# A change to a kernel

A Trainium2 kernel in raw Bass. Each change is traced through the code before it is run; then its result is given, and at the end why.

## The inputs

From the reference program:

~~~python
D_MODEL = 1024
BATCH = 1
SEQ = 256
DEPTH = 4
N_MIXERS = 3
HEAD_DIM = 64
N_HEADS = 12
MIX_WIDTH = N_HEADS * HEAD_DIM
N_MEM = 256
N_MEM_HEADS = 4
MEM_WIDTH = N_MEM_HEADS * HEAD_DIM
ROPE_DIM = HEAD_DIM // 4
ROPE_THETA = 500000.0
POS_OFFSET_RANGE = 8192
IDX_HEADS = 8
IDX_DIM = 64
TOPK_MAX = 256
QBLOCK_A = 64
DIL_PAIRS = ((128, 1), (512, 4), (2048, 16))
B_GROUP_HEADS = 4
B_V_DIM = MIX_WIDTH // B_GROUP_HEADS
MOBA_BLOCK = 256
MOBA_TOPK = 3
QBLOCK_C = 16
D_FF = -(-8 * D_MODEL // (3 * 256)) * 256
ALPHA = (2 * DEPTH) ** 0.25
BETA = (8 * DEPTH) ** -0.25
LN_EPS = 1e-5
WIDTH_A = 3 * MIX_WIDTH + IDX_HEADS * IDX_DIM + IDX_HEADS + IDX_DIM + MEM_WIDTH
WIDTH_BC = 3 * MIX_WIDTH + MEM_WIDTH
DEPTH_2 = 2
RW_HEADS = 8
RW_HEAD = 64
RW_DIM = RW_HEADS * RW_HEAD
RW_LORA_W = 64
RW_LORA_A = 64
RW_LORA_G = 128
RW_SPLITS = [RW_DIM, 2 * RW_DIM, 3 * RW_DIM, 3 * RW_DIM + RW_LORA_W,
             3 * RW_DIM + RW_LORA_W + RW_LORA_A]
SG_GROUPS = 4
SG_CHUNK = 128
def setup_inputs(seed=0):
    out = dict(first_inputs(seed))
    for name, value in second_inputs(seed + 1).items():
        if name != "x":
            out[name + "_2"] = value
    return out
def setup_inputs(seed=0):
    import zlib
    import numpy as np
    out = dict(_drawn_inputs(seed))
    spreads = {}
    factors = {'mem_ln_g': 8.0,
     'mem_ln_b': 5.239,
     'idx_kn_g': 6.04,
     'idx_kn_b': 8.0,
     'rw_w2_2': 8.0,
     'rw_a0_2': 2.786,
     'rw_k_k_2': 6.945,
     'rw_k_a_2': 4.851,
     'rw_gn_g_2': 8.0,
     'rw_gn_b_2': 8.0,
     'sg_ln_g_2': 8.0,
     'sg_ln_b_2': 8.0,
     'mla_q_norm_2': 8.0,
     'mla_kv_norm_2': 8.0,
     'moe_b_group_2': 8.0,
     'moe_b_expert_2': 8.0}
    for name, (base, spread) in spreads.items():
        noise = np.random.default_rng([zlib.crc32(name.encode()), seed]).standard_normal(out[name].shape)
        drawn = base * np.exp(spread * noise) if base else spread * noise
        out[name] = jnp.asarray(drawn.astype(out[name].dtype))
    for name, factor in factors.items():
        out[name] = (out[name] * factor).astype(out[name].dtype)
    return out
~~~

## The kernel

This version passes the check below. Parts that the changes do not touch are left out, as marked.

~~~python
import math
from contextlib import ExitStack, contextmanager
import numpy as np
import concourse.bass as bass
from concourse import mybir
ALU = mybir.AluOpType
ACT = mybir.ActivationFunctionType
AX = mybir.AxisListType
F32 = mybir.dt.float32
I32 = mybir.dt.int32
U32 = mybir.dt.uint32
P = 128
D = 1024
SEQ = 256
NT = SEQ // P
# ... lines 16 to 35 left out
RW_HEADS, RW_DIM = 8, 512
# ... lines 37 to 40 left out
AB_IN = RW_SHIFT + 1024
MLA_HEADS = 16
MLA_IN = 256 + 256 + 32
RMS_EPS = 1e-6
# ... lines 45 to 51 left out
RING = 12
# ... lines 53 to 64 left out
AB_LORA = (1536, 256)
AB_KEYS, AB_QUERIES, AB_VALUES = (512, 512), (0, 512), (1024, 512)
AB_MIXED = (AB_LORA, AB_KEYS, AB_QUERIES, AB_VALUES)
# ... lines 68 to 78 left out
    lo = ROUTER_CONST + CONST_AT[name][0] - CONST_AT["numbers"][0]
    return slice(lo, lo + CONST_AT[name][1])
def shape_constants():
    c = np.zeros((P, CONST_WIDTH), np.float32)
    def put(name, a):
        at, n = CONST_AT[name]
# ... lines 85 to 95 left out
    strict, upto = same & (row < col), same & (row <= col)
# ... lines 97 to 112 left out
    def __init__(self, sem, ahead=0):
        self.sem = sem
# ... lines 115 to 118 left out
    def next(self, k=1):
        self.n += k
        return self.value()
# ... lines 122 to 143 left out
def build(nc, A, out):
    ctx = ExitStack()
    with ctx:
        def sem(name):
            return ctx.enter_context(nc.semaphore(name))
        def psum(name, banks):
            return ctx.enter_context(nc.psum_tensor(name, [P, banks, 512], F32))
        ring = ctx.enter_context(nc.sbuf_tensor("ring", [P, RING, SLOT], F32))
        x = ctx.enter_context(nc.sbuf_tensor("x", [P, NT, D], F32))
        ident = ctx.enter_context(nc.sbuf_tensor("ident", [P, P], F32))
# ... lines 154 to 160 left out
        def at(offset, *dims):
            n = math.prod(dims)
            assert offset + n <= ARENA, (offset, dims)
            v = arena[:, offset:offset + n]
            if len(dims) == 1:
                return v
            names = "abcde"[:len(dims)]
            return v.rearrange(f"p ({' '.join(names)}) -> p {' '.join(names)}",
                               **dict(zip(names, dims)))
# ... lines 170 to 172 left out
        PROJ = 6144
# ... lines 174 to 221 left out
        gated = at(PAIR + 4096, NT, P)
        moe_sum = at(2048, NT, D)
        moe_x = at(PAIR + 4352, NT, 2, 4, P)
        p_ab = at(PROJ, NT, AB_IN)
# ... lines 226 to 232 stand in the diff
        rw_WT = at(RW + 12288, 4, P)
        rw_state = at(RW + 12800, 4, 64)
        rw_decay = at(RW + 13056, NT, 4, 2)
        stat8 = at(RW + 13072, NT, 8)
        rw_bonus = at(RW + 13088, NT, 8)
        rw_zero = at(RW + 13104, P)
# ... lines 239 to 245 stand in the diff
        loraT = at(2560, NT, 2, P)
        sg_square = at(3072, 512)
        mla_v = at(PROJ, NT, MLA_HEADS * 64)
        mlaT = at(PROJ + 2048, 25, SEQ)
# ... lines 250 to 275 left out
        lin = psum("lin", 4)
        trp = psum("trp", 2)
        sco = psum("sco", 2)
        slot_full = [sem(f"slot_full{s}") for s in range(RING)]
        slots_used = sem("slots_used")
        x_loaded, input_loaded = sem("x_loaded"), sem("input_loaded")
        proj_done = sem("proj_done")
# ... lines 283 to 305 left out
        rest_hidden = [sem(f"rest_hidden{n}") for n in range(SECOND_LAYERS)]
        rest_output = [sem(f"rest_output{n}") for n in range(SECOND_LAYERS)]
        rest_added = [sem(f"rest_added{n}") for n in range(SECOND_LAYERS)]
        gm_full, gm_done = sem("gm_full"), sem("gm_done")
        vec_for_pe, vec_for_act = sem("vec_for_pe"), sem("vec_for_act")
        act_for_pe, act_for_vec = sem("act_for_pe"), sem("act_for_vec")
        pe_for_act, pe_for_vec = sem("pe_for_act"), sem("pe_for_vec")
        shift_loaded = [sem(f"shift_loaded{n}") for n in range(len(AB_MIXED))]
# ... lines 314 to 319 stand in the diff
        pool_step = sem("pool_step")
        out_written = sem("out_written")
        def kind_of(layer):
            return layer % 3
# ... lines 324 to 338 left out
        block = ctx.enter_context(nc.Block())
        @block.sync
        def _(sp):
            free = Tally(slots_used, ahead=RING)
            place = [0]
# ... lines 344 to 349 left out
            def load(s, lo, hi, src):
# ... lines 351 to 353 left out
                sp.dma_start(dst, src).then_inc(slot_full[s], 16)
# ... lines 355 to 363 left out
            def load_units_out(w):
                def halves(s, u, c):
# ... lines 366 to 426 left out
            def const(name):
# ... lines 428 to 525 left out
        def _(pe):
            full = [Tally(s) for s in slot_full]
            place = [0]
# ... lines 529 to 542 left out
            t_vec, t_act = Tally(vec_for_pe), Tally(act_for_pe)
# ... lines 544 to 555 left out
            def mm(o, lhsT, rhs, start=True, stop=True):
                return nc.tensor.matmul(o, lhsT, rhs, start=start, stop=stop)
# ... lines 558 to 586 left out
            def linear_by_tile(srcT, K, widths, between, told_apart=False):
# ... lines 588 to 590 left out
                for i, n in enumerate(widths):
                    pair = 2 * (lin_items[0] % 2)
# ... lines 593 to 613 left out
            def linear_chunk(srcT, K, n, after_each=None):
                kt = K // P
                per = min(4, kt)
                pair = 2 * (lin_items[0] % 2)
# ... lines 618 to 634 left out
            def next_memory_kv(between):
                even_lin()
                pair = 2 * (lin_items[0] % 2)
# ... lines 638 to 649 left out
            def transposes(pieces, free_slots=0):
                b = tr_items[0] % 2
                tr_items[0] += 1
                if t_tr.due():
                    pe.wait_ge(tr_done, t_tr.value())
                for j, src in enumerate(pieces):
                    ins = nc.tensor.transpose(trp[0:src.free_size(), b, j * P:(j + 1) * P], src, ident[:, :])
                    if j == len(pieces) - 1:
                        ins.then_inc(tr_full, 1)
                    elif free_slots:
                        ins.then_inc(slots_used, 1)
                        free_slots -= 1
                assert not free_slots
# ... lines 663 to 671 left out
            def await_transposes():
                pe.wait_ge(tr_done, tr_items[0])
# ... lines 674 to 684 left out
            def attend(units):
                def values(h):
# ... lines 687 to 710 left out
            def attend_pairs(pairs, between=None, banks_free=None):
# ... lines 712 to 739 left out
                def values(i):
# ... lines 741 to 797 left out
            def unit_values(u, banks, proj):
                pe.wait_ge(unit_PT_done, 2 * u + 2)
                flat = banks.rearrange("p a b -> p (a b)")
# ... lines 801 to 808 left out
            def ffn():
# ... lines 810 to 849 left out
                last.then_inc(pe_for_vec, 1)
# ... lines 851 to 856 left out
            def linear_columns(srcT, chunks, between=None):
                for c in range(chunks):
                    pair = 2 * (lin_items[0] % 2)
                    lin_items[0] += 1
                    if t_proj.due():
                        pe.wait_ge(proj_done, t_proj.value())
# ... lines 863 to 874 left out
            def mixer_ab():
                def held_chunk(n, per, t, w):
                    if t_proj.due():
                        pe.wait_ge(proj_done, t_proj.value())
                    lin_items[0] += 1
                    if not w:
                        w += [ring[:, slot(), 0:per * n].rearrange("p (k n) -> p k n", k=per) for _ in range(KD // per)]
                    for k in range(KD):
                        last = mm(lin[:, t, 0:n], xT[:, k, t * P:(t + 1) * P], w[k // per][:, k % per, :], start=k == 0, stop=k == KD - 1)
                    last.then_inc(lin_full, 1)
                even_lin()
                linear_by_tile(xT, D, (512, 512), lambda: x_columns(1, 1), True)
                s = place[0] % RING
                hold(5)
                pe.wait_ge(vec_for_pe, t_vec.next())
                transposes([ring[:, s, 1024 + g * P:1024 + (g + 1) * P] for g in range(SG_GROUPS)], 2)
                lora = slot(5)
                hold(1)
                hold(3)
                w = []
                for t in range(NT):
                    held_chunk(256, KD, t, w)
# ... lines 897 to 946 stand in the diff
                    await_transposes()
                    if t == 1:
                        pe.wait_ge(y_read, t)
                    for h in range(RW_HEADS):
                        r = slice(64 * (h % 2), 64 * (h % 2) + 64)
                        if t_gm.due():
                            pe.wait_ge(gm_done, t_gm.value())
                        queries = rwT[r, h // 2, 0:2, :].rearrange("p a b -> p (a b)")
                        mm(sco[:, h % 2, 0:2 * P], rwT[r, h // 2, 2, :], queries)
# ... lines 956 to 962 stand in the diff
                        mm(lin[:, 2, c], rw_G[:, h, 2 * P:3 * P], v[:, c])
                    for h in range(RW_HEADS):
# ... lines 965 to 985 stand in the diff
                        last = mm(lin[64 * (h % 2):64 * (h % 2) + 64, 0, h // 2 * P:(h // 2 + 1) * P], rw_kk[:, t, 64 * h:64 * h + 64], rw_XT[:, h, :])
                    last.then_inc(pe_for_act, 1)
                    zero, finite = rw_zero[0:1, :], ring[0:1, const, 0:256]
                    for o in range(2):
                        mm(lin[:, 2 + o, 0:256], zero, finite, stop=False)
                    for h in range(RW_HEADS):
                        mm(lin[:, 2 + h % 2, h // 2 * 64:h // 2 * 64 + 64], rw_XT[:, h, :], rw_Z[:, 64 * h:64 * h + 64], start=False, stop=False)
                    pe.wait_ge(act_for_pe, t_act.next())
                    for half in range(2):
                        rs = slice(64 * half, 64 * half + 64)
                        head_rows = [slice(64 * (h % 2), 64 * (h % 2) + 64) for h in range(RW_HEADS)]
                        pe.wait_ge(vec_for_pe, t_vec.next())
# ... lines 998 to 1008 left out
                        pe.wait_ge(act_for_pe, t_act.next())
# ... lines 1010 to 1012 left out
                        last.then_inc(pe_for_vec, 1)
# ... lines 1014 to 1016 left out
                    last.then_inc(pe_for_vec, 1)
# ... lines 1018 to 1021 left out
                await_transposes()
                def last_rows():
                    pe.wait_ge(ya_done, 2)
                    transposes([p_ab[:, 1, b * P:(b + 1) * P] for b in range(4)], 2)
                    await_transposes()
                pe.wait_ge(y_read, NT)
                output_linear(mixT, 0, last_rows)
            def mla():
                def pair_of_banks():
                    pair = 2 * (lin_items[0] % 2)
# ... lines 1032 to 1035 left out
                def columns_of_heads(w, width, first, free_slots=0):
                    for c in range(2):
                        pair = pair_of_banks()
# ... lines 1039 to 1057 left out
                pair = pair_of_banks()
# ... lines 1059 to 1066 left out
                for c in range(2):
                    pair = pair_of_banks()
# ... lines 1069 to 1103 left out
            def moe(layer):
# ... lines 1105 to 1123 left out
                banks = [tr_items[0] % 2, 1 - tr_items[0] % 2]
# ... lines 1125 to 1348 left out
        def _(act):
# ... lines 1350 to 1353 left out
            t_vec, t_pe = Tally(vec_for_act), Tally(pe_for_act)
# ... lines 1355 to 1357 left out
            proj_items = [0]
# ... lines 1359 to 1363 left out
            def evacuate_chunks(K, chunks, dst):
                for lo, n in chunks:
                    act.wait_ge(slots_used, used.next(max(1, K // 512)))
                    pair = 2 * (lin_items[0] % 2)
# ... lines 1368 to 1465 left out
            def mixer_ab():
                even_lin()
                for lo, n in (AB_GATE, AB_UNIT):
                    act.wait_ge(lin_full, t_lin.next())
                    pair = 2 * (lin_items[0] % 2)
                    lin_items[0] += 1
                    proj_items[0] += 1
                    nc.scalar.activation(p_ab[:, :, lo:lo + n], lin[:, pair:pair + 2, 0:n], ACT.Gelu_apprx_tanh).then_inc(proj_done, 1)
                evacuate_transposes(wmT)
                def held_chunk(which, t):
                    lo, n = AB_MIXED[which]
                    act.wait_ge(lin_full, t_lin.next())
                    lin_items[0] += 1
                    proj_items[0] += 1
                    nc.scalar.activation(p_ab[:, t, lo:lo + n], lin[:, t, 0:n], ACT.Copy).then_inc(proj_done, 1)
                def shift(which):
                    lo, n = AB_MIXED[which]
                    dst = shifted[which]
                    act.wait_ge(proj_done, proj_items[0])
                    act.dma_start(dst[16:P, :, :], p_ab[15:P - 1, :, lo:lo + n]).then_inc(shift_loaded[which], 16)
                    act.dma_start(dst[1:16, :, :], p_ab[0:15, :, lo:lo + n]).then_inc(shift_loaded[which], 16)
                    act.dma_start(dst[0:1, 1, :], p_ab[P - 1:P, 0, lo:lo + n]).then_inc(shift_loaded[which], 16)
                held_chunk(0, 0)
                held_chunk(0, 1)
                shift(0)
                act.wait_ge(vec_for_act, t_vec.next())
                nc.scalar.activation(p_ab[:, :, 1536:1600], p_ab[:, :, 1536:1600], ACT.Tanh)
                nc.scalar.activation(p_ab[:, :, 1664:1792], p_ab[:, :, 1664:1792], ACT.Sigmoid).then_inc(act_for_pe, 1)
                held_chunk(1, 0)
# ... lines 1495 to 1528 stand in the diff
                    act.wait_ge(pe_for_act, t_pe.next())
                    nc.scalar.activation(rw_WT.rearrange("p a b -> p (a b)"), lin[:, 0, :], ACT.Copy).then_inc(act_for_pe, 1)
                    for half in range(2):
                        rs = slice(64 * half, 64 * half + 64)
                        act.wait_ge(pe_for_act, t_pe.next())
                        nc.scalar.activation(rw_SA[rs, :, :], lin[rs, 2:4, 0:256], ACT.Copy, scale=-1.0).then_inc(act_for_pe, 1)
# ... lines 1535 to 1538 left out
            def evacuate_columns(dst, chunks):
                for c in chunks:
                    act.wait_ge(slots_used, used.next(2))
                    pair = 2 * (lin_items[0] % 2)
                    lin_items[0] += 1
                    proj_items[0] += 1
                    nc.scalar.activation(dst[:, 4 * c:4 * c + 4, :].rearrange("p a b -> p (a b)"),
                                         lin[:, pair:pair + 2, :].rearrange("p a b -> p (a b)"), ACT.Copy).then_inc(proj_done, 1)
            def mla():
                def evacuate_full(dst, scale=1.0):
                    act.wait_ge(lin_full, t_lin.next())
                    pair = 2 * (lin_items[0] % 2)
# ... lines 1551 to 1555 left out
                    nc.scalar.activation(dst, src, ACT.Copy, scale=scale).then_inc(proj_done, 1)
# ... lines 1557 to 1578 left out
            def moe(layer):
# ... lines 1580 to 1589 left out
                banks = [tr_items[0] % 2, 1 - tr_items[0] % 2]
# ... lines 1591 to 1702 left out
        def _(pool):
# ... lines 1704 to 1707 left out
            with rounds(pool, ROOTS // 2, {asked: 2}):
                for b in range(2):
                    pool.wait_ge(root_asked, asked.next())
                    nc.gpsimd.tensor_tensor(root_out[:, b, :], root_in[:, b, :], root_power, ALU.pow).then_inc(root_done, 1)
        @block.vector
        def _(dve):
            used = Tally(slots_used)
            t_step = Tally(dve_step)
            t_proj = Tally(proj_done)
            t_act, t_pe = Tally(act_for_vec), Tally(pe_for_vec)
# ... lines 1718 to 1721 left out
            t_root = Tally(root_done)
            logit_items = [0]
            t_gm, t_gm_done = Tally(gm_full), Tally(gm_done)
            t_y = Tally(y_added)
# ... lines 1726 to 1732 stand in the diff
            place = [0]
            def passed(n, loads=1):
                for _ in range(n):
                    ring_fill[place[0] % RING] += 16 * loads
                    place[0] += 1
                used.skip(n)
            def own_slot(loads):
                s = place[0] % RING
                passed(1, loads)
                dve.wait_ge(slot_full[s], ring_fill[s])
                return s
            def ask_root(v, op, c, scale=None):
                b, n = root_items[0] % 2, v.shape[1]
                root_items[0] += 1
                if scale is None:
                    V.tensor_scalar(root_in[:, b, 0:n], v, c, None, op).then_inc(root_asked, 1)
                else:
                    V.tensor_scalar(root_in[:, b, 0:n], v, scale, c, ALU.mult, op).then_inc(root_asked, 1)
                return root_out[:, b, 0:n]
            def rsqrt(v, op, c):
                answer = ask_root(v, op, c)
                dve.wait_ge(root_done, t_root.next())
                return answer
            def normalise(rows, t, s, dst=None):
# ... lines 1757 to 1764 left out
                V.scalar_tensor_tensor(dst[:, t, :], rows[:, t, :], mean_var[:, t, 0:1], ring[:, s, 0:D], ALU.subtract, ALU.mult).then_inc(dve_step, 1)
                dve.wait_ge(dve_step, t_step.next())
                dve.wait_ge(root_done, t_root.next())
                V.scalar_tensor_tensor(dst[:, t, :], dst[:, t, :], rstd, ring[:, s, D:2 * D],
                                       ALU.mult, ALU.add).then_inc(ln_done, 1)
            def add_and_normalise(alpha):
                complete = used.n
                s = own_slot(2)
                for t in range(NT):
                    if t == 0:
                        dve.wait_ge(pe_for_vec, t_pe.next())
# ... lines 1776 to 1822 left out
            def store_unit(u, banks):
                flat = banks.rearrange("p a b -> p (a b)")
# ... lines 1825 to 1830 left out
            def attend_pairs(masks, blocks, between=None):
                base, count = pairs_done[0], len(masks)
                pairs_done[0] += count
                def maxima(i):
                    j, mask = base + i, masks[i]
# ... lines 1836 to 1903 left out
            def select_keys():
                for t in range(NT):
# ... lines 1906 to 1910 left out
                    V.tensor_scalar(dsa_mask[:, t, :], idx_score[:, t, :], TAKEN, 1.0, ALU.is_equal, ALU.subtract).then_inc(dve_step, 1)
# ... lines 1912 to 1919 left out
            def spread(v, n):
                return v.unsqueeze(2).to_broadcast([P, v.shape[1], n])
            def centre_and_scale(v, sq, n, eps):
# ... lines 1923 to 1928 left out
                V.tensor_tensor(v, v, spread(s, n), ALU.subtract).then_inc(dve_step, 1)
# ... lines 1930 to 1936 left out
                V.tensor_tensor(v, v, spread(rsqrt(s, ALU.add, eps), n), ALU.mult).then_inc(dve_step, 1)
                dve.wait_ge(dve_step, t_step.next())
            def mixer_ab():
                def settle(ins):
                    ins.then_inc(dve_step, 1)
                    dve.wait_ge(dve_step, t_step.next())
                def later_slot(loads):
# ... lines 1944 to 1951 stand in the diff
                sg = own_slot(5)
                lora, lora_filled = later_slot(5)
                mu, mu_filled = later_slot(1)
                p0, p0_filled = later_slot(3)
                passed(7)
                const, const_filled = later_slot(1)
                gn, gn_filled = later_slot(2)
                w0, a0 = [ring[:, lora, 1024 + 512 * n:1536 + 512 * n] for n in range(2)]
                k_k, k_a, r_k = [ring[:, p0, 512 * n:512 * n + 512] for n in range(3)]
                gn_g, gn_b = [ring[:, gn, 512 * n:512 * n + 512] for n in range(2)]
                groups = lambda v: v.rearrange("p (g d) -> p g d", g=SG_GROUPS)
                heads = lambda v: v.rearrange("p (h d) -> p h d", h=RW_HEADS)
                tiles = lambda v: v.unsqueeze(1).to_broadcast([P, NT, v.shape[1]])
                ws = groups(ring[:, sg, 1024:1536])
                V.tensor_tensor(ws, ws, ring[:, sg, 1540:1540 + P].unsqueeze(1).to_broadcast([P, SG_GROUPS, P]), ALU.mult).then_inc(vec_for_pe, 1)
                dve.wait_ge(proj_done, t_proj.next())
                for t in range(NT):
                    z = p_ab[:, t, 2304:2816]
                    centre_and_scale(groups(z), groups(sg_square), P, LN_EPS)
                    settle(V.tensor_tensor(z, z, ring[:, sg, 0:512], ALU.mult))
                    ins = V.tensor_tensor(z, z, ring[:, sg, 512:1024], ALU.add)
                    if t == 0:
                        settle(ins)
                ins.then_inc(vec_for_pe, 1)
# ... lines 1976 to 1982 stand in the diff
                dve.wait_ge(slot_full[mu], mu_filled)
                mixed(0).then_inc(vec_for_act, 1)
                dve.wait_ge(proj_done, t_proj.next())
                t_proj.skip(8)
                dve.wait_ge(pe_for_vec, t_pe.next())
                for t in range(NT):
                    for g in range(SG_GROUPS):
# ... lines 1990 to 2029 stand in the diff
                    y = heads(rw_y)
                    v = p_ab[:, t, 1024:1536]
                    s = stat8[:, 0, :]
                    settle(V.tensor_reduce(s, y, AX.X, ALU.add))
                    yield
                    settle(V.tensor_scalar(s, s, 1.0 / 64, None, ALU.mult))
                    settle(V.tensor_tensor(y, y, spread(s, 64), ALU.subtract))
                    yield
                    settle(V.tensor_tensor(rw_pexc, rw_y, rw_y, ALU.mult))
# ... lines 2039 to 2045 left out
                    settle(V.tensor_tensor(rw_tmp, rw_tmp, gn_b, ALU.add))
                    yield
                    dve.wait_ge(root_done, t_root.next())
                    settle(V.tensor_tensor(y, y, spread(answer, 64), ALU.mult))
                    yield
                    settle(V.tensor_tensor(rw_y, rw_y, gn_g, ALU.mult))
                    yield
                    settle(V.tensor_tensor(rw_y, rw_y, rw_tmp, ALU.add))
                    yield
                    V.tensor_tensor(p_ab[:, t, 0:512], rw_y, rw_g[:, t, :], ALU.mult).then_inc(ya_done, 1)
# ... lines 2056 to 2085 stand in the diff
                    for half in range(2):
                        dve.wait_ge(pe_for_vec, t_pe.next())
                        if t + half < 2:
                            settle(V.tensor_tensor(rw_state, rw_state, lin[:, 0, 0:256].rearrange("p (a d) -> p a d", a=4), ALU.add))
                            ins = V.tensor_tensor(rw_state, rw_state, rw_decay[:, t, :, half].unsqueeze(2).to_broadcast([P, 4, 64]), ALU.mult)
                            if half == 0:
                                ins.then_inc(vec_for_pe, 1)
                            else:
                                settle(ins)
                    dve.wait_ge(pe_for_vec, t_pe.next())
# ... lines 2096 to 2101 left out
                    rest = finish(t)
                for _ in rest:
                    pass
            def mla():
# ... lines 2106 to 2110 left out
                dve.wait_ge(proj_done, t_proj.next())
# ... lines 2112 to 2117 left out
                answers = [ask_root(squares[:, 2 * t:2 * t + 2], ALU.add, RMS_EPS, 1.0 / 256) for t in range(NT)]
                for t in range(NT):
                    dve.wait_ge(root_done, t_root.next())
# ... lines 2121 to 2123 left out
                ins.then_inc(vec_for_pe, 1)
                cos, sin = [rope2[:, 32 * n:32 * n + 32].rearrange("p (t f) -> p t f", t=NT) for n in range(2)]
                dve.wait_ge(proj_done, t_proj.next())
# ... lines 2127 to 2427 left out
~~~

## The check

Each version is built for the chip and then run in the instruction-level simulator with its race detector on. The run must end, and the outputs must be finite and agree with the reference within bounds. A version can fail by a data race, a semaphore race, a deadlock, NaN or inf, wrong values, a read of memory that it has not written, or a refusal by the build. The simulator fills memory that was never written with NaN and refuses most reads of bytes that still belong to an earlier tile.

## Change 1, to the kernel above

~~~diff
--- before.py
+++ after.py
@@ -226,7 +226,8 @@
         RW = PROJ + NT * AB_IN
         rwT = at(RW, 4, 4, P)
         rw_G = at(RW + 2048, RW_HEADS, 4 * P)
-        shifted = [at(RW + 2048, NT, 256)] + [at(RW + 2560 + 1024 * n, NT, 512) for n in range(2)] + [at(4096, NT, 512)]
+        shifted = [at(RW + 2048, NT, 256)] + [at(RW + 2560 + 1024 * n, NT, 512) for n in range(2)]
+        shifted_values = [at(4096, 512), at(RW + 12288, 512)]
         rw_kk, rw_b, rw_g = [at(RW + 6144 + 1024 * n, NT, 512) for n in range(3)]
         rw_a, rw_tmp, rw_lw, rw_e, rw_pinv, rw_pexc = [at(RW + 9216 + 512 * n, 512) for n in range(6)]
         rw_square = at(RW + 9216 + 512 * 3, NT, 512)
@@ -239,7 +240,9 @@
         rw_X = at(0, RW_HEADS, P)
         rw_XT = at(1024, RW_HEADS, P)
         rw_T1 = at(2048, RW_HEADS, P)
-        rw_BT = at(3072, RW_HEADS, P)
+        rw_BT = [at(3072, RW_HEADS, P), at(RW + 9216 + 512 * 2, RW_HEADS, P)]
+        rw_rate = [rw_lw, p_ab[:, 0, 1792:2304]]
+        rw_gain = [rw_a, p_ab[:, 1, 1792:2304]]
         rw_Z, rw_Y0, rw_y = [at(4096 + 512 * n, 512) for n in range(3)]
         rw_SA = at(4096 + 1536, 2, 256)
         wmT = at(2048, SG_GROUPS, P)
@@ -314,6 +317,7 @@
         lin_full = sem("lin_full")
         ya_done = sem("ya_done")
         exps_done = sem("exps_done")
+        units_gated, tile_ready = sem("units_gated"), sem("tile_ready")
         y_read = sem("y_read")
         dve_step = sem("dve_step")
         root_asked, root_done = sem("root_asked"), sem("root_done")
@@ -897,50 +901,47 @@
                 w = []
                 for t in range(NT):
                     held_chunk(512, 4, t, w)
-                await_transposes()
+                pe.wait_ge(act_for_pe, t_act.next())
+                transposes([p_ab[:, t, 1536 + b * P:1536 + (b + 1) * P] for t in range(NT) for b in range(2)])
                 pe.wait_ge(vec_for_pe, t_vec.next())
                 for t in range(NT):
                     for g in range(SG_GROUPS):
                         last = mm(sco[:, t, g * P:(g + 1) * P], wmT[:, g, :], p_ab[:, t, 2304 + g * P:2304 + (g + 1) * P])
                 last.then_inc(pe_for_vec, 1)
-                pe.wait_ge(act_for_pe, t_act.next())
-                transposes([p_ab[:, t, 1536 + b * P:1536 + (b + 1) * P] for t in range(NT) for b in range(2)])
                 await_transposes()
-                def decay_and_rate(t):
-                    mm(lin[:, 2, :], loraT[0:64, t, 0, :], ring[0:64, lora, 0:512])
-                    return mm(lin[:, 3, :], loraT[64:128, t, 0, :], ring[64:128, lora, 0:512])
-                decay_and_rate(0)
-                pe.wait_ge(vec_for_pe, t_vec.next())
+                for t, banks in ((0, lin[:, 2:4, :]), (1, trp[:, :, :])):
+                    mm(banks[:, 0, :], loraT[0:64, t, 0, :], ring[0:64, lora, 0:512])
+                    mm(banks[:, 1, :], loraT[64:128, t, 0, :], ring[64:128, lora, 0:512]).then_inc(pe_for_vec, 1)
+                pe.wait_ge(units_gated, 1)
                 for t in range(NT):
                     last = mm(sco[:, t, :], loraT[:, t, 1, :], ring[:, lora, 512:1024])
                 last.then_inc(pe_for_vec, 1)
-                w = []
+                w, values = [], []
                 held_chunk(512, 4, 0, w)
-                values = []
-                const = (place[0] + 2) % RING
+                const = (place[0] + 2 + 1) % RING
                 full_const = full[const]
                 def decays(t, freed):
                     upto, strict = ring[:, const, P:2 * P], ring[:, const, 0:P]
-                    ins = mm(lin[:, 3, :], upto, rw_lw)
+                    ins = mm(lin[:, 3, :], upto, rw_rate[t])
                     if freed:
                         ins.then_inc(slots_used, freed)
-                    mm(lin[:, 2, :], strict, rw_lw)
+                    mm(lin[:, 2, :], strict, rw_rate[t])
                     for pair in range(4):
-                        last = mm(sco[:, t, 2 * pair:2 * pair + 2], rw_lw[:, pair * P:(pair + 1) * P], ring[:, const, 10 * P:10 * P + 2])
+                        last = mm(sco[:, t, 2 * pair:2 * pair + 2], rw_rate[t][:, pair * P:(pair + 1) * P], ring[:, const, 10 * P:10 * P + 2])
                     last.then_inc(pe_for_act, 1)
                 pe.wait_ge(slot_full[const], full_const.n + 16)
                 pe.wait_ge(vec_for_pe, t_vec.next())
                 decays(0, 1)
                 held_chunk(512, 4, 1, w)
+                held_chunk(512, 4, 0, values)
                 pe.wait_ge(exps_done, 1)
-                decay_and_rate(1).then_inc(pe_for_vec, 1)
-                held_chunk(512, 4, 0, values)
-                pe.wait_ge(vec_for_pe, t_vec.next(2))
+                pe.wait_ge(vec_for_pe, t_vec.next())
                 decays(1, 0)
                 held_chunk(512, 4, 1, values)
                 hold(1)
                 hold(2)
                 for t in range(NT):
+                    pe.wait_ge(tile_ready, t + 1)
                     for pair in range(4):
                         c = slice(pair * P, (pair + 1) * P)
                         transposes([rw_kk[:, t, c], p_ab[:, t, c], rw_b[:, t, c], p_ab[:, t, 512 + pair * P:512 + (pair + 1) * P]])
@@ -956,7 +957,7 @@
                         mm(sco[:, h % 2, 2 * P:4 * P], rwT[r, h // 2, 3, :], queries).then_inc(gm_full, 1)
                     pe.wait_ge(gm_done, t_gm.n + 2)
                     if t == 0:
-                        pe.wait_ge(vec_for_pe, t_vec.next(2))
+                        pe.wait_ge(vec_for_pe, t_vec.next())
                     v = p_ab[:, t, 1024:1536]
                     for h in range(RW_HEADS):
                         c = slice(64 * h, 64 * h + 64)
@@ -965,21 +966,30 @@
                         c = slice(64 * h, 64 * h + 64)
                         last = mm(lin[:, 3, c], rw_G[:, h, 3 * P:4 * P], v[:, c])
                     last.then_inc(pe_for_act, 1)
-                    for level in range(6):
+                    halves = [range(4 * g, 4 * g + 4) for g in range(2)]
+                    for g in range(2):
+                        pe.wait_ge(vec_for_pe, t_vec.next())
+                        for h in halves[g]:
+                            last = nc.tensor.transpose(sco[:, g, h % 4 * P:(h % 4 + 1) * P], rw_BT[0][:, h, :], ident[:, :])
+                        last.then_inc(pe_for_vec, 1)
+                    for level in range(1, 6):
                         for g in range(2):
-                            pe.wait_ge(vec_for_pe, t_vec.next())
-                            for h in range(4 * g, 4 * g + 4):
-                                last = mm(lin[:, g, h % 4 * P:(h % 4 + 1) * P], rw_BT[:, h, :], rw_X[:, h, :])
-                                if t + level + h == 0:
+                            pe.wait_ge(vec_for_pe, t_vec.next(1 if level == 1 or g == 0 else 2))
+                            for h in halves[g]:
+                                last = mm(lin[:, g, h % 4 * P:(h % 4 + 1) * P], rw_BT[level % 2][:, h, :], rw_X[:, h, :])
+                                if t + h == 0 and level == 2:
                                     last.then_inc(slots_used, 10)
                             last.then_inc(pe_for_act, 1)
                         for g in range(2):
                             pe.wait_ge(act_for_pe, t_act.next())
-                            for h in range(4 * g, 4 * g + 4):
+                            if level > 1 and g == 1:
+                                pe.wait_ge(vec_for_pe, t_vec.next())
+                            if level < 5:
+                                for h in halves[g]:
+                                    last = mm(sco[:, g, h % 4 * P:(h % 4 + 1) * P], rw_XT[:, h, :], rw_T1[:, h, :])
+                                last.then_inc(pe_for_vec, 1)
+                            for h in halves[g]:
                                 last = mm(lin[:, 2 + g, h % 4 * P:(h % 4 + 1) * P], rw_T1[:, h, :], rw_XT[:, h, :])
-                            if level < 5:
-                                for h in range(4 * g, 4 * g + 4):
-                                    last = mm(sco[:, g, h % 4 * P:(h % 4 + 1) * P], rw_XT[:, h, :], rw_T1[:, h, :])
                             last.then_inc(pe_for_vec, 1)
                     pe.wait_ge(vec_for_pe, t_vec.next())
                     for h in range(RW_HEADS):
@@ -1495,34 +1505,45 @@
                 held_chunk(1, 1)
                 shift(1)
                 evacuate_transposes(loraT.rearrange("p t b q -> p (t b) q"))
-                def sigmoids():
+                def sigmoids(t):
                     act.wait_ge(vec_for_act, t_vec.next())
-                    nc.scalar.activation(rw_tmp, rw_tmp, ACT.Sigmoid)
-                    nc.scalar.activation(rw_a, rw_a, ACT.Sigmoid).then_inc(act_for_vec, 1)
+                    nc.scalar.activation(rw_rate[t], rw_rate[t], ACT.Sigmoid)
+                    nc.scalar.activation(rw_gain[t], rw_gain[t], ACT.Sigmoid).then_inc(act_for_vec, 1)
                 def exponents(t):
                     act.wait_ge(pe_for_act, t_pe.next())
+                    if t:
+                        act.wait_ge(tile_ready, t)
                     nc.scalar.activation(rw_e, lin[:, 3, :], ACT.Exp)
                     nc.scalar.activation(rw_pinv, lin[:, 3, :], ACT.Exp, scale=-1.0)
                     nc.scalar.activation(rw_pexc, lin[:, 2, :], ACT.Exp).then_inc(exps_done, 1)
                     nc.scalar.activation(rw_decay[:, t, :, :].rearrange("p a b -> p (a b)"), sco[:, t, 0:8], ACT.Exp).then_inc(act_for_vec, 1)
-                sigmoids()
+                def shift_values(t):
+                    lo, n = AB_VALUES
+                    act.wait_ge(proj_done, proj_items[0])
+                    act.dma_start(shifted_values[t][16:P, :], p_ab[15:P - 1, t, lo:lo + n]).then_inc(shift_loaded[3], 16)
+                    act.dma_start(shifted_values[t][1:16, :], p_ab[0:15, t, lo:lo + n]).then_inc(shift_loaded[3], 16)
+                    if t == 0:
+                        act.dma_start(shifted_values[1][0:1, :], p_ab[P - 1:P, 0, lo:lo + n]).then_inc(shift_loaded[3], 16)
+                for t in range(NT):
+                    sigmoids(t)
                 held_chunk(2, 0)
                 exponents(0)
                 held_chunk(2, 1)
                 shift(2)
-                sigmoids()
                 held_chunk(3, 0)
+                shift_values(0)
                 exponents(1)
                 held_chunk(3, 1)
-                shift(3)
                 used.skip(4 + 4 + 1 + 6 + 2)
                 for t in range(NT):
                     for pair in range(4):
                         evacuate_transposes(rwT[:, pair, :, :])
+                    if t == 0:
+                        shift_values(1)
                     act.wait_ge(pe_for_act, t_pe.next())
                     nc.scalar.activation(rw_Z, lin[:, 2, :], ACT.Copy)
                     nc.scalar.activation(rw_Y0, lin[:, 3, :], ACT.Copy)
-                    for level in range(6):
+                    for level in range(1, 6):
                         for g in range(2):
                             act.wait_ge(pe_for_act, t_pe.next())
                             nc.scalar.activation(rw_T1[:, 4 * g:4 * g + 4, :].rearrange("p h k -> p (h k)"), lin[:, g, :], ACT.Copy).then_inc(act_for_pe, 1)
@@ -1726,7 +1747,6 @@
             t_taken = Tally(y_taken)
             t_combined, t_selection = Tally(combined), Tally(selection_used)
             root_items = [0]
-            shifts = [0]
             pairs_done = [0]
             V = nc.vector
             ring_fill = [0] * RING
@@ -1944,8 +1964,9 @@
                     s = place[0] % RING
                     passed(1, loads)
                     return s, ring_fill[s]
-                for which in range(len(AB_MIXED)):
+                for which in range(len(AB_MIXED) - 1):
                     V.memset(shifted[which][0:1, 0, :], 0.0)
+                V.memset(shifted_values[0][0:1, :], 0.0)
                 V.memset(rw_zero[0:1, :], 0.0)
                 settle(V.memset(rw_state, 0.0))
                 passed(4)
@@ -1976,7 +1997,7 @@
                 def mixed(which):
                     lo, n = AB_MIXED[which]
                     ps, before = p_ab[:, :, lo:lo + n], shifted[which]
-                    dve.wait_ge(shift_loaded[which], 48 * (1 + shifts[0]))
+                    dve.wait_ge(shift_loaded[which], 48)
                     settle(V.tensor_tensor(before, before, ps, ALU.subtract))
                     settle(V.tensor_tensor(before, before, tiles(ring[:, mu, lo:lo + n]), ALU.mult))
                     return V.tensor_tensor(ps, ps, before, ALU.add)
@@ -1990,40 +2011,66 @@
                         c = slice(P * g, P * g + P)
                         last = V.scalar_tensor_tensor(groups(p_ab[:, t, 2304:2816])[:, g, :], sco[:, t, c], ring[:, sg, 1536 + g:1537 + g],
                                                       p_ab[:, t, 1792 + P * g:1792 + P * g + P], ALU.add, ALU.mult)
-                last.then_inc(vec_for_pe, 1)
+                last.then_inc(units_gated, 1)
+                dve.wait_ge(units_gated, 1)
+                def mixed_values(t):
+                    lo, n = AB_VALUES
+                    ps, before = p_ab[:, t, lo:lo + n], shifted_values[t]
+                    dve.wait_ge(shift_loaded[3], (48, 80)[t])
+                    settle(V.tensor_tensor(before, before, ps, ALU.subtract))
+                    settle(V.tensor_tensor(before, before, ring[:, mu, lo:lo + n], ALU.mult))
+                    return V.tensor_tensor(ps, ps, before, ALU.add)
+                dve.wait_ge(slot_full[lora], lora_filled)
+                for t, banks in ((0, lin[:, 2:4, :]), (1, trp[:, :, :])):
+                    dve.wait_ge(pe_for_vec, t_pe.next())
+                    V.tensor_tensor(rw_rate[t], banks[:, 0, :], w0, ALU.add)
+                    V.tensor_tensor(rw_gain[t], banks[:, 1, :], a0, ALU.add).then_inc(vec_for_act, 1)
+                dve.wait_ge(pe_for_vec, t_pe.next())
+                V.tensor_copy(rw_g, sco[:, :, :])
+                for t in range(NT):
+                    dve.wait_ge(act_for_vec, t_act.next())
+                    V.tensor_scalar(rw_rate[t], rw_rate[t], -math.exp(-0.5), None, ALU.mult).then_inc(vec_for_pe, 1)
                 settle(mixed(1))
                 dve.wait_ge(slot_full[p0], p0_filled)
                 keys = p_ab[:, :, 512:1024]
                 settle(V.tensor_tensor(rw_kk, keys, tiles(k_k), ALU.mult))
                 settle(V.tensor_tensor(rw_square, rw_kk, rw_kk, ALU.mult))
                 settle(V.tensor_reduce(stat8.rearrange("p t h -> p (t h)"), rw_square.rearrange("p t (h d) -> p (t h) d", h=RW_HEADS), AX.X, ALU.add))
-                for t in range(NT):
-                    settle(V.tensor_tensor(heads(rw_kk[:, t, :]), heads(rw_kk[:, t, :]), spread(rsqrt(stat8[:, t, :], ALU.max, 1e-24), 64), ALU.mult))
-                dve.wait_ge(slot_full[lora], lora_filled)
-                def rates(t):
-                    r, k = [p_ab[:, t, 512 * n:512 * n + 512] for n in range(2)]
-                    dve.wait_ge(pe_for_vec, t_pe.next())
-                    V.tensor_tensor(rw_tmp, lin[:, 2, :], w0, ALU.add)
-                    V.tensor_tensor(rw_a, lin[:, 3, :], a0, ALU.add).then_inc(vec_for_act, 1)
-                    if t == 0:
-                        V.tensor_copy(rw_g, sco[:, :, :])
-                    dve.wait_ge(act_for_vec, t_act.next())
-                    V.tensor_scalar(rw_lw, rw_tmp, -math.exp(-0.5), None, ALU.mult).then_inc(vec_for_pe, 1)
-                    V.tensor_tensor(rw_b[:, t, :], rw_kk[:, t, :], rw_a, ALU.mult)
-                    settle(V.scalar_tensor_tensor(shifted[1][:, 0, :], rw_a, 1.0, k_a, ALU.subtract, ALU.mult))
-                    settle(V.scalar_tensor_tensor(k, shifted[1][:, 0, :], 1.0, k, ALU.add, ALU.mult))
-                    if t == 0:
-                        settle(mixed(2))
+                answers = [ask_root(stat8[:, t, :], ALU.max, 1e-24) for t in range(NT)]
+                for t in range(NT):
+                    dve.wait_ge(root_done, t_root.next())
+                    settle(V.tensor_tensor(heads(rw_kk[:, t, :]), heads(rw_kk[:, t, :]), spread(answers[t], 64), ALU.mult))
+                def rows_of(t):
+                    return [p_ab[:, t, 512 * n:512 * n + 512] for n in range(2)]
+                def keys_and_gains(t):
+                    r, k = rows_of(t)
+                    V.tensor_tensor(rw_b[:, t, :], rw_kk[:, t, :], rw_gain[t], ALU.mult)
+                    settle(V.scalar_tensor_tensor(shifted[1][:, t, :], rw_gain[t], 1.0, k_a, ALU.subtract, ALU.mult))
+                    settle(V.scalar_tensor_tensor(k, shifted[1][:, t, :], 1.0, k, ALU.add, ALU.mult))
+                def bonuses(t):
+                    r, k = rows_of(t)
                     settle(V.tensor_tensor(rw_tmp, r, k, ALU.mult))
                     settle(V.tensor_tensor(rw_tmp, rw_tmp, r_k, ALU.mult))
                     settle(V.tensor_reduce(rw_bonus[:, t, :], heads(rw_tmp), AX.X, ALU.add))
+                def keys_decayed(t):
                     dve.wait_ge(act_for_vec, t_act.next())
                     V.tensor_tensor(rw_kk[:, t, :], rw_kk[:, t, :], rw_pexc, ALU.mult)
+                    V.tensor_tensor(rw_b[:, t, :], rw_b[:, t, :], rw_pinv, ALU.mult)
+                def rows_decayed(t):
+                    r, k = rows_of(t)
                     V.tensor_tensor(r, rw_e, r, ALU.mult)
-                    V.tensor_tensor(rw_b[:, t, :], rw_b[:, t, :], rw_pinv, ALU.mult)
-                    V.tensor_tensor(k, k, rw_pinv, ALU.mult).then_inc(vec_for_pe, 1)
-                for t in range(NT):
-                    rates(t)
+                    V.tensor_tensor(k, k, rw_pinv, ALU.mult).then_inc(tile_ready, 1)
+                    dve.wait_ge(tile_ready, t + 1)
+                for t in range(NT):
+                    keys_and_gains(t)
+                keys_decayed(0)
+                settle(mixed(2))
+                bonuses(0)
+                rows_decayed(0)
+                mixed_values(0).then_inc(vec_for_pe, 1)
+                bonuses(1)
+                keys_decayed(1)
+                rows_decayed(1)
                 dve.wait_ge(slot_full[const], const_filled)
                 dve.wait_ge(slot_full[gn], gn_filled)
                 def finish(t):
@@ -2056,30 +2103,43 @@
                 flat = lambda v, g: v[:, 4 * g:4 * g + 4, :].rearrange("p h k -> p (h k)")
                 rest = iter(())
                 for t in range(NT):
-                    eye = ident[:, :].unsqueeze(1).to_broadcast([P, RW_HEADS, P])
+                    eye = ident[:, :].unsqueeze(1).to_broadcast([P, 4, P])
                     for h in range(RW_HEADS):
                         dve.wait_ge(gm_full, t_gm.next())
                         V.tensor_tensor(rw_G[:, h, :], sco[:, h % 2, :], ring[:, const, 0:4 * P], ALU.mult).then_inc(gm_done, 1)
                         t_gm_done.skip(1)
-                        if h < 2:
-                            V.tensor_copy((rw_X, rw_XT)[h], eye)
                     dve.wait_ge(gm_done, t_gm_done.n)
-                    if t == 0:
-                        mixed(3).then_inc(vec_for_pe, 1)
-                        shifts[0] += 1
-                    for level in range(7):
+                    def block(level, g):
+                        mask = ring[:, const, (4 + level) * P:(5 + level) * P].unsqueeze(1).to_broadcast([P, 4, P])
+                        return V.tensor_tensor(rw_BT[level % 2][:, 4 * g:4 * g + 4, :], rw_G[:, 4 * g:4 * g + 4, 0:P], mask, ALU.mult)
+                    four = lambda v, g: v[:, 4 * g:4 * g + 4, :]
+                    for g in range(2):
+                        block(0, g).then_inc(vec_for_pe, 1)
+                    for g in range(2):
+                        ins = block(1, g)
+                    settle(ins)
+                    for g in range(2):
+                        ins = V.tensor_tensor(four(rw_XT, g), eye, four(rw_BT[0], g), ALU.subtract)
+                    settle(ins)
+                    for g in range(2):
+                        dve.wait_ge(pe_for_vec, t_pe.next())
+                        V.tensor_tensor(four(rw_X, g), eye, sco[:, g, :].rearrange("p (h k) -> p h k", h=4), ALU.subtract).then_inc(vec_for_pe, 1)
+                    for level in range(1, 6):
+                        if level < 5:
+                            for g in range(2):
+                                block(level + 1, g)
+                        if t + level == 1:
+                            mixed_values(1)
                         for g in range(2):
-                            if level:
+                            if level < 5:
                                 dve.wait_ge(pe_for_vec, t_pe.next())
-                                ins = V.tensor_tensor(flat(rw_XT, g), flat(rw_XT, g), lin[:, 2 + g, :], ALU.subtract)
-                            if 0 < level < 6:
-                                V.tensor_tensor(flat(rw_X, g), flat(rw_X, g), sco[:, g, :], ALU.subtract)
-                            if level < 6:
-                                mask = ring[:, const, (4 + level) * P:(5 + level) * P].unsqueeze(1).to_broadcast([P, 4, P])
-                                ins = V.tensor_tensor(rw_BT[:, 4 * g:4 * g + 4, :], rw_G[:, 4 * g:4 * g + 4, 0:P], mask, ALU.mult)
-                            if level < 6 or g == 1:
+                                V.tensor_tensor(flat(rw_X, g), flat(rw_X, g), sco[:, g, :], ALU.subtract).then_inc(vec_for_pe, 1)
+                            dve.wait_ge(pe_for_vec, t_pe.next())
+                            ins = V.tensor_tensor(flat(rw_XT, g), flat(rw_XT, g), lin[:, 2 + g, :], ALU.subtract)
+                            if level < 5 or g == 1:
                                 ins.then_inc(vec_for_pe, 1)
                             next(rest, None)
+                        next(rest, None)
                     for _ in rest:
                         pass
                     V.memset(stat8[:, 1, 0:1], 0.0).then_inc(vec_for_pe, 1)
~~~

### Trace

1. Hunks in order.
   - Buffers: the NT-wide values shift buffer becomes `shifted_values` at 4096 and RW+12288, 512 each. `rw_BT` becomes two buffers, 3072 and RW+10240. `rw_rate` and `rw_gain` are per tile, tile 1's being aliases of `p_ab[:, 0, 1792:2304]` and `p_ab[:, 1, 1792:2304]`.
   - Semaphores: `units_gated` and `tile_ready` are new.
   - PE: lora transposes move before the unit matmuls. Decay and rate products of both tiles run together, into lin banks 2 and 3 and trp. Level 0 becomes transposes of `rw_BT[0]`.
   - ACT: two `sigmoids(t)` come first, `exponents(1)` waits on `tile_ready`, and `shift_values` issues 3 then 2 DMAs.
   - DVE: `rates` is split. The rate scaling moves ahead of `mixed(1)` and the key norm. `mixed_values` and the level loop are rewritten.

2. Transposes moved earlier. PE waits `act_for_pe`, raised by the sigmoid over 1664:1792, which follows the Tanh on ACT. `transposes` itself waits on `tr_done` when due. The unit matmuls then read `wmT`, whose evacuation ACT issues before the Tanh and the sigmoid that raises `act_for_pe`. The removed `await_transposes()` is covered by that later ACT increment.

3. PSUM of the decay products. Does trp still hold lora transposes when tile 1 writes `trp[:, :, :]`? `await_transposes()` stands before it, so they have been evacuated. Tile 0 uses lin 2:4; the earlier Gelu read of that pair precedes the awaited `act_for_pe` on ACT. The g product into sco waits `pe.wait_ge(units_gated, 1)`, raised by the last DVE read of sco. These close.

4. Count of `vec_for_pe`. DVE raises 1 at the `ws` mask product and 2 at the second tile's z. The unit gate now raises `units_gated` instead. The two rate scalings raise 3 and 4, and `mixed_values(0)` raises 5. PE waits 1 (wm transposes), 2 (unit matmuls), 3 (`decays(0)`), 4 (`decays(1)`), 5 (values at t == 0). The numbers agree, so `decays(0)` starts once `rw_rate[0]` is scaled.

5. PSUM under `decays`. `decays(0)` writes lin 3, lin 2 and sco bank 0. DVE's reads of lin 2:4 and the copy `V.tensor_copy(rw_g, sco[:, :, :])` precede increment 3 in its queue. `decays(1)` waits `exps_done` 1, which ACT raises after its reads of lin 3 and 2. These close.

6. What do the exponents overwrite? `exponents(0)` waits only `pe_for_act` from `decays(0)`, then writes `rw_e`, `rw_pinv` and `rw_pexc`. From the list at RW + 9216 + 512n, `rw_e` is RW+10752..11264 and `rw_pinv` is RW+11264..11776. The unchanged line `rw_square = at(RW + 9216 + 512 * 3, NT, 512)` covers RW+10752..11776: exactly those two buffers.

7. When is `rw_square` live? After the scalings, DVE runs `settle(mixed(1))`, waits for `p0`, forms `rw_kk`, writes `rw_square` with `tensor_tensor`, and reads it in `tensor_reduce`. All of this follows increments 3 and 4. In the version before, the square and reduction stood ahead of `rates(0)`, hence ahead of the increment that released `decays(0)`, and queue order protected the alias. That order is now reversed.

8. Does another wait protect it? Chain: DVE raises 3; PE, after `held_chunk(512, 4, 0, w)` and `slot_full[const]`, runs `decays(0)`; ACT, after `held_chunk(2, 0)`, runs `exponents(0)`. `held_chunk` waits on `proj_done`, raised by ACT. The `if t:` guard skips `tile_ready` for t == 0, and `tile_ready` would come later anyway. ACT's `sigmoids` wait on `vec_for_act`, raised before the scaling. Conversely, DVE first waits `act_for_vec` for the exponents in `keys_decayed(0)`, after the reduction; its earlier two waits there belong to the sigmoids. No edge exists in either direction. ACT's write of `rw_e` and `rw_pinv` is unordered with DVE's write and read of `rw_square`. The engines are independent streams joined only by semaphores, as the Trainium skill's architecture overview states.

9. Consequence. If the exponents land first, `rw_square` replaces `exp` and `exp(-)`, which `rows_decayed(0)` and `keys_decayed(0)` use. If they land between the square and the reduction, the norms are wrong. Only exponents landing after the reduction give the right values, and nothing enforces that.

10. `shift_loaded[3]`. `mixed_values(0)` waits 48, after `tile_ready` 1 was raised. From `tile_ready` 1, PE transposes and ACT evacuates four pairs, then `shift_values(1)` issues two DMAs on the same semaphore. It stands just before ACT's `pe_for_act` wait whose producer needs `vec_for_pe` 5. Can those increments help meet the 48? By the printed waits, yes: nothing orders them after DVE's wait. The skill's DMA page warns of exactly two DMAs in flight sharing one semaphore. This is a second fault.

11. `exponents(1)` against DVE's tile 0. It waits `tile_ready` 1, raised by the last read of `rw_pinv`. Closed by that line. `rw_BT[1]`, RW+10240..11264, covers `rw_lw` and `rw_e`. It is first written after `rows_decayed(1)`, whose inputs required the decay matmuls and exponents to be complete. Closed too.

12. `shifted_values[1]` shares `rw_WT`. `mixed_values(1)` runs at t = 0, level 1, before DVE's later increments that let PE finish the levels and ACT write `rw_WT`. `shifted_values[0]` shares `rw_Z`, written after increment 5. No clash is found.

13. Level counts. For levels 2 to 5, PE waits 2 increments for g 0's X and XT when `next(1 if level == 1 or g == 0 else 2)` is combined with the extra wait at g == 1 of the previous level. Per level 1–4, DVE raises four; PE takes g 0 one, g 1 two, then one in the second loop. Level 5 raises one, taken by the following wait. Totals match, so no hang shows.

14. Weighing. The `rw_square` alias is unordered on every schedule and is reached early in the mixer; the shift semaphore comes later. The forecast is a data race between ACT's exponents of tile 0 and DVE's key squares.

Verdict before the run: it fails with a data race (chance of passing: 5 in 100).

### Result

The version deadlocked.

~~~text
DeadlockException: Deadlock detected!
simulate(): machine quiescent with 21 timeline(s) still parked — deadlock:
  core 0 I-10378: parked on SemWait { wait: SyncWait { sync_type: semaphore, id: 176, ant_name: Some("act_for_vec"), wait_mode: sem_ge_imm, wait_value: Some(4), wait_reg: None }, receive_overhead_ns: 7 }
  core 0 I-5112: parked on SemWait { wait: SyncWait { sync_type: semaphore, id: 108, ant_name: Some("slot_full8"), wait_mode: sem_ge_imm, wait_value: Some(384), wait_reg: None }, receive_overhead_ns: 12 }
  core 0 I-548: parked on SemWait { wait: SyncWait { sync_type: semaphore, id: 112, ant_name: Some("slots_used"), wait_mode: sem_ge_imm, wait_value: Some(225), wait_reg: None }, receive_overhead_ns: 0 }
  core 0 I-8513: parked on SemWait { wait: SyncWait { sync_type: semaphore, id: 177, ant_name: Some("pe_for_act"), wait_mode: sem_ge_imm, wait_value: Some(1), wait_reg: None }, receive_overhead_ns: 8 }
[cut]
~~~

## Trying a fix

The message is cut and names no engines. By the code, `act_for_vec` 4 is likely DVE in `keys_decayed(0)`, `pe_for_act` 1 ACT in `exponents(0)`, `slot_full8` 384 PE before `decays(0)`, and `slots_used` 225 the loading queue. DVE's slot order is sg, lora, mu, p0, seven weight slots, const, gn. After the query chunk PE has taken five weight slots; the two value slots follow, so const is `place[0] + 2`. The change's `+ 2 + 1` names gn, twelve after sg and so in sg's place of the ring (`RING = 12`). Its load likely needs the slot that `decays(0, 1)` frees, behind PE's own wait. PE must await and read the const slot, which precedes that reuse; releasing earlier would still multiply by the wrong slot.

~~~diff
--- before.py
+++ after.py
@@ -919,5 +919,5 @@
                 w, values = [], []
                 held_chunk(512, 4, 0, w)
-                const = (place[0] + 2 + 1) % RING
+                const = (place[0] + 2) % RING
                 full_const = full[const]
                 def decays(t, freed):
~~~

PE again waits for the slot that holds the triangular constants, in agreement with DVE's `passed(7)`, so `decays(0)` can run and free the next place. No count changes. The deadlock may have hidden the unordered `rw_square` alias of steps 6 to 8 and the shared `shift_loaded[3]` of step 10. Both still look real by the printed waits, so a race report is the likely outcome. Chance of passing: 8 in 100.

The patched version failed with a data race.

~~~text
RaceCondition: Single-core race (core 0)
WRITE(arena) without proper synchronization with prior op READ(arena) which is DVE instruction #784, but this WRITE is only synchronized with DVE instructions through #777.
Prior Instruction I-10357 : DVE TensorReduce wait:S[dve_step]>=254 out=[dt.float32@arena_set+24848:[[25056, 128], [1, 16]]] in=[dt.float32@arena_set+22528:[[25056, 128], [64, 16], [1, 64]]] op=AluOpType.add axis=AxisListType.X  update:S[dve_step]++1
Current Instruction I-8513 : ACT Activation wait:S[pe_for_act]>=1 out=[dt.float32@arena_set+22528:[[25056, 128], [1, 512]]] in=[dt.float32@lin_set+1536:[[2048, 128], [1, 512]], 0, 1, 0] func=ActivationFunctionType.Exp 
~~~

### A second try, on top of the first

The first fault is gone: ACT passes its wait for `pe_for_act` 1 and runs `exponents(0)`. The fault of steps 6 to 8, hidden until now, shows. `stat8` starts at RW + 13072, which the message gives as 24848, so RW is 11776 and 22528 is RW + 10752: `rw_e`, and also `rw_square`. ACT's first Exp write is unordered with DVE's `tensor_reduce` of the squares, since the change scales the rates before the key norm. The squares need storage no exponent writes. RW + 4608 to RW + 5632 lies in `rw_G`, past `shifted[2]`, which ends at RW + 4608; only DVE fills `rw_G`, later in its queue. A wait would instead hold the exponents back. Step 10's fault is mended too: `shift_values(1)` must follow the 48 on `shift_loaded[3]`.

~~~diff
--- before.py
+++ after.py
@@ -231,5 +231,5 @@
         rw_kk, rw_b, rw_g = [at(RW + 6144 + 1024 * n, NT, 512) for n in range(3)]
         rw_a, rw_tmp, rw_lw, rw_e, rw_pinv, rw_pexc = [at(RW + 9216 + 512 * n, 512) for n in range(6)]
-        rw_square = at(RW + 9216 + 512 * 3, NT, 512)
+        rw_square = at(RW + 4608, NT, 512)
         rw_WT = at(RW + 12288, 4, P)
         rw_state = at(RW + 12800, 4, 64)
@@ -1540,4 +1540,5 @@
                         evacuate_transposes(rwT[:, pair, :, :])
                     if t == 0:
+                        act.wait_ge(shift_loaded[3], 48)
                         shift_values(1)
                     act.wait_ge(pe_for_act, t_pe.next())
~~~

The squares and exponents no longer share bytes, and the arena does not grow. The last two shift loads now come after the three that DVE's wait for 48 counts, so they cannot race with it; those three need nothing that ACT issues later, so no cycle arises. What remains is a left-out buffer aliasing RW + 4608, or a further fault in the new level loop or its PSUM banks that stopped runs have hidden. The traced counts agree. Chance of passing: 77 in 100.

The patched version passed the check.

The pass confirms the index, the moved `rw_square` and the ordered shift loads together; no run tested the last two hunks apart, and the patched version was not run on a chip. It cures the faults and keeps the change. The new wait holds ACT's queue until tile 0's value loads land; a semaphore for each tile would spare that. The first try guessed at the loader's left-out lines and at the engines.

## Why change 1 failed

The rule is the code's slot arithmetic: an index must name the slot that its reader needs, and the release that lets that slot be loaded must not depend on the wait for it, as it does when both stand in one queue with the wait first. Before the change, `const` was the place plus 2, so the wait needed no release of sg. A chip would hang too: the Trainium skill's page on debugging hangs lists unsatisfiable semaphore waits as a cause.

For the alias, queue order had kept the reduction ahead of the release of `decays(0)`. For the shift loads, an uncounted increment must be ordered after the wait or after the increments it counted; before, one `shift(3)` raised all 48.

The trace in hindsight. Step 1 never listed the changed line `const = (place[0] + 2 + 1) % RING`, and step 8 passed over `slot_full[const]` as a wait that completes. The last sentence of step 4 fails on the same wait: the increments agree, but `decays(0)` also stands behind `slot_full[const]` and never starts. Counting 4 + 7 slots before the constants and taking 12 modulo `RING` would have shown it.

The alias of steps 6 to 9 is genuine. The deadlock came first, since ACT never reached the exponents; with the index mended, the run reported that race. The patched version moves `rw_square` off both exponent buffers.

Step 10's fault follows from the printed waits, but no run reported it. The patched version orders the later two loads after the counted three.

Step 13's opening is wrong: PE takes one increment for g 0 and two for g 1 from level 2 on, then one more; the totals still match.

To carry over. When a change touches an index into a ring of slots, count the slots from the loader's order, reduce modulo the ring size, and check that the release allowing that slot's load does not depend on the wait on it.
